# A change to a kernel

A Trainium2 kernel in raw Bass. Each change is traced through the code before it is run; then its result is given, and at the end why.

## The inputs

From the reference program:

~~~python
D_MODEL = 1024
BATCH = 1
SEQ = 256
DEPTH = 2
HEAD_DIM = 64
A_HEADS = 4
A_KV_HEADS = 2
A_GROUP = A_HEADS // A_KV_HEADS
A_WINDOW = 128
B_HEADS = 4
B_Q_RANK = 256
B_KV_RANK = 128
B_NOPE = 64
B_ROPE = 32
B_V = HEAD_DIM
ROPE_THETA = 10000.0
C_HEADS = 8
C_KV_HEADS = 2
C_GROUP = C_HEADS // C_KV_HEADS
C_CMP_BLOCK = 32
C_CMP_STRIDE = 16
C_CMP_HIDDEN = 128
C_SEL_BLOCK = 64
C_SEL_TOP = 16
C_WINDOW = 512
Q_BLOCK = 128
SEL_Q_BLOCK = 64
D_FF = 4096
N_EXPERTS = 8
TOP_K = 2
D_FF_EXPERT = 3584
NORM_EPS = 1e-6
NEG_INF = -1e30
A_Q_COLS = A_HEADS * HEAD_DIM
A_KV_COLS = A_KV_HEADS * HEAD_DIM
C_Q_COLS = C_HEADS * HEAD_DIM
C_KV_COLS = C_KV_HEADS * HEAD_DIM
C_GATE_COLS = C_HEADS * 3
IN_SPLITS = (A_Q_COLS, A_KV_COLS, A_KV_COLS, B_Q_RANK, B_KV_RANK, B_ROPE, C_Q_COLS,
             C_KV_COLS, C_KV_COLS, C_KV_COLS, C_KV_COLS, C_KV_COLS, C_KV_COLS, C_GATE_COLS)
N_IN = sum(IN_SPLITS)
MIX_WIDTH = A_HEADS * HEAD_DIM + B_HEADS * B_V + C_HEADS * HEAD_DIM
~~~

The reference program's inputs, by name, type and shape:

~~~text
x: float32 [1, 256, 1024]
positions: int32 [1, 256]
w_in: float32 [2, 1024, 2232]
a_sinks: float32 [2, 4]
g_cq: float32 [2, 256]
w_uq: float32 [2, 256, 384]
g_ckv: float32 [2, 128]
w_ukv: float32 [2, 128, 512]
c_w1_k: float32 [2, 32, 64, 128]
c_w2_k: float32 [2, 128, 64]
c_pe_k: float32 [2, 32, 64]
c_w1_v: float32 [2, 32, 64, 128]
c_w2_v: float32 [2, 128, 64]
c_pe_v: float32 [2, 32, 64]
g_oa: float32 [2, 256]
g_ob: float32 [2, 256]
g_oc: float32 [2, 512]
w_o: float32 [2, 1024, 1024]
g_pre_mix: float32 [2, 1024]
g_post_mix: float32 [2, 1024]
g_pre_ffn: float32 [2, 1024]
g_post_ffn: float32 [2, 1024]
ffn_w_gate: float32 [1, 1024, 4096]
ffn_w_up: float32 [1, 1024, 4096]
ffn_w_down: float32 [1, 4096, 1024]
moe_router: float32 [1, 1024, 8]
moe_w_gate: float32 [1, 8, 1024, 3584]
moe_w_up: float32 [1, 8, 1024, 3584]
moe_w_down: float32 [1, 8, 3584, 1024]
~~~

## The kernel

This version passes the check below. Parts that the changes do not touch are left out, as marked.

~~~python
from contextlib import ExitStack
import numpy as np
import concourse.bass as bass
from concourse import mybir
ALU = mybir.AluOpType
ACT = mybir.ActivationFunctionType
F32 = mybir.dt.float32
BF16 = mybir.dt.bfloat16
F32R = mybir.dt.float32r
I32 = mybir.dt.int32
AX_X = mybir.AxisListType.X
P = 128
D = 1024
S = 256
NT = S // P
DEPTH = 2
KD = D // P
EPS = 1e-6
HEAD = 64
A_HEADS, A_KV, A_WINDOW = 4, 2, 128
B_HEADS, B_QR, B_KVR, B_NOPE, B_ROPE = 4, 256, 128, 64, 32
C_HEADS, C_KV = 8, 2
CMP_BLOCK, CMP_STRIDE = 32, 16
N_CMP = (S - CMP_BLOCK) // CMP_STRIDE + 1
D_FF, D_FFE, N_EXP = 4096, 3584, 8
N_IN = 2232
QK_SCALE = HEAD ** -0.5
# ... lines 28 to 36 left out
PIECE = 2048
RING = 6
SPLITS = 3
FCH = 512
ECH = D_FFE // FCH
# ... lines 42 to 49 stand in the diff
MOE_AT = MIXER_AT[1] + N_MIXER
A_SLOPES = [2.0 ** (-8.0 * (i + 1) / A_HEADS) for i in range(A_HEADS)]
C_SLOPES = [2.0 ** (-8.0 * (i + 1) / C_HEADS) for i in range(C_HEADS)]
# ... lines 53 to 56 left out
CONSTS = [("ident", P), ("tri", P), ("iota", P), ("dist_a", SPAN), ("dist_c", SPAN), ("mask_b", SPAN),
          ("dist_cmp", NT * N_CMP), ("inv_freq", B_ROPE // 2), ("has_cmp", NT)]
# ... lines 59 to 64 left out
def constants():
# ... lines 66 to 68 left out
    cend = np.arange(N_CMP) * CMP_STRIDE + CMP_BLOCK - 1
# ... lines 70 to 84 left out
        self.sem, self.per_round = sem, per_round
    def at(self, rnd, k):
        return rnd * self.per_round + k
def decoder_kernel(nc, x_in, pos_in, consts_in, w, out):
    with ExitStack() as ctx:
        def sb(name, shape, dt=F32):
            return ctx.enter_context(nc.sbuf_tensor(name, shape, dt))
        def stage(name, per_round):
            return Stage(ctx.enter_context(nc.semaphore(name)), per_round)
        ps = ctx.enter_context(nc.psum_tensor("ps", [P, 8, 512], F32))
        def view(t, off, dims, p0=0, np_=P):
            pitch = 1
            for n in t.shape[1:]:
                pitch *= n
            return bass.AP(t, p0 * pitch + off, [[pitch, np_]] + [list(d) for d in dims])
        zone_at = -(-nc.sbuf_base // 32) * 32
        zone = sb("zone", [P, 16384])
        def split_view(name, off, dims):
            return nc.alloc_sbuf_tensor_at(name, [P] + dims, F32R, offset=zone_at + 4 * off)
        raw = sb("raw", [P, RING, PIECE])
# ... lines 105 to 111 left out
        w_uq = sb("w_uq", [P, 2, 384])
        w_ukv = sb("w_ukv", [P, 512])
        w2 = sb("w2", [P, 2, HEAD])
        pe_raw = sb("pe_raw", [16, 2, P])
        pe_t = sb("pe_t", [P, 2, 16])
# ... lines 117 to 120 left out
        g_cq = sb("g_cq", [P, DEPTH, 2])
        g_ckv = sb("g_ckv", [P, DEPTH])
# ... lines 123 to 130 left out
        kc_t = sb("kc_t", [P, 16])
        mean = sb("mean", [P, 8])
# ... lines 133 to 139 left out
        gate = sb("gate", [P, NT, 3 * C_HEADS])
# ... lines 141 to 159 left out
        HN, HT, FO = 0, 2048, 4096
        hn = zv(HN, NT, D)
# ... lines 162 to 170 left out
        Z = 6144
        aq_t = zv(Z, 2, S)
        akv = zv(Z + 512, 512)
# ... lines 174 to 176 left out
        KS, KW, XS, BL = Z + 2048, Z + 2560, Z + 3072, Z + 4096
        ksv = zv(KS, 512)
        kwv = zv(KW, 512)
        bl = zv(BL, NT, 416)
        CQN = BL + 832
        cqn_t = zv(CQN, 3, S)
        qn = zv(CQN + 768, NT, 256)
        kvb = zv(CQN + 1280, NT, 512)
        ROPE_IN = CQN + 2304
        ROPE_A, ROPE_B, ROPE_O = ROPE_IN + 320, ROPE_IN + 640, ROPE_IN + 960
        p_cmp = zv(ROPE_IN, 16, 32)
# ... lines 188 to 205 left out
        small_landed = stage("small_landed", 0)
# ... lines 207 to 230 left out
        proj_out_a = stage("proj_out_a", 7)
        proj_out_d = stage("proj_out_d", 6)
        lat_sq = stage("lat_sq", 4)
        lat_ready = stage("lat_ready", 1)
# ... lines 235 to 241 stand in the diff
        qk_out = stage("qk_out", 3)
        pe_turned = stage("pe_turned", 1)
        blk_ready = stage("blk_ready", 2)
# ... lines 245 to 296 left out
        y_ready = stage("y_ready", 0)
        scattered = stage("scattered", 0)
        added = stage("added", 0)
# ... lines 300 to 305 stand in the diff
            def load(n, r, src, k):
                if n >= RING or not isinstance(r, int):
                    wait_piece(sp, lo_ready, n - RING, r)
                width = src.shape[-1]
# ... lines 310 to 316 stand in the diff
                     [:, HALF_F * i:HALF_F * (i + 1), :], HALF_F)
            def up_pieces(n, r, wt, ch):
                for half in range(2):
                    load(n + half, r, wt.rearrange("(p k) (c n) -> c p k n", k=KD, n=FCH)[ch]
# ... lines 321 to 325 left out
            def w1_load(layer):
                if layer:
                    sp.wait_ge(hid_done.sem, hid_done.at(layer - 1, 2))
                for i, name in enumerate(("c_w1_k", "c_w1_v")):
                    sp.dma_start(w1[:, i, :].rearrange("p (a e) -> p a e", e=P),
                                 w[name][layer].rearrange("(a b) d e -> (b d) a e", b=2)).then_inc(w1_landed.sem, 16)
            def aux_loads(layer):
                if layer:
                    sp.wait_ge(ckv_done.sem, ckv_done.at(layer - 1, 2))
                    sp.wait_ge(latup_done.sem, latup_done.at(layer - 1, 4))
                for dst, src in (
                    (w_uq[:, :, :], w["w_uq"][layer].rearrange("(p k) n -> p k n", k=2)),
                    (w_ukv[:, :], w["w_ukv"][layer]),
                    (w2[:, 0, :], w["c_w2_k"][layer]),
# ... lines 340 to 411 left out
        def _(pool):
            chain = [0]
            def to_rstd(a, n, stage_in, count, stage_out):
                pool.wait_ge(stage_in.sem, count)
                chain[0] += 1
                pool.tensor_scalar(var[:, a:a + n], mean[:, a:a + n], EPS, None, ALU.add).then_inc(pool_chain.sem, 1)
# ... lines 418 to 434 left out
        def _(pe):
            ident = c("ident")
# ... lines 437 to 440 left out
            def piece_view(n, off, dims):
                at = n % SPLITS * PIECE + off
                return view(w_hi, at, dims), view(w_lo, at, dims)
            def turn_h(b):
                for t in range(NT):
                    pe.wait_ge(hn_ready.sem, hn_ready.at(b, t + 1))
                    for half in range(2):
                        for k in range(4):
                            last = pe.transpose(ps[:, 2 * t + half, k * P:(k + 1) * P],
                                                view(zone, HN + t * D + 4 * half + k, [[KD, P]]), ident)
                        last.then_inc(hn_turned.sem, 1)
            def project(layer):
                def begin(i):
                    wait_piece(pe, lo_ready, MIXER_AT[layer] + i, 0)
# ... lines 455 to 461 stand in the diff
                                      k == 0, k == KD - 1)
                    return last
                def token_major(bank, col, i, a, n, t):
                    for k in range(KD):
                        last = passes(ps[:, bank, col:col + n],
                                      (h_hi[:, k, t * P:(t + 1) * P], h_lo[:, k, t * P:(t + 1) * P]),
                                      wcols(i, k, a, n), k == 0, k == KD - 1)
                    return last
                def keys_values(bank, i):
                    feature_major(bank, 0, i, 0)
                    for t in range(NT):
# ... lines 473 to 515 stand in the diff
                    for t in range(NT):
                        last = pe.transpose(ps[:, 3, k * S + t * P:k * S + (t + 1) * P],
# ... lines 518 to 535 stand in the diff
                    pe.wait_ge(blk_ready.sem, blk_ready.at(layer, i + 1))
                    for a in range(16):
                        last = pe.matmul(ps[:, 6, 32 * i:32 * i + 30],
# ... lines 539 to 544 stand in the diff
                        last = pe.transpose(ps[:, 3, pair * S + t * P:pair * S + (t + 1) * P],
                                            qn[:, t, pair * P:(pair + 1) * P], ident)
                last.then_inc(qk_turned.sem, 1)
# ... lines 548 to 554 stand in the diff
                    for t in range(NT):
                        last = pe.transpose(ps[:, 7, i * S + t * P:i * S + (t + 1) * P],
                                            zone[:, ROPE_O + i * S + t * P:ROPE_O + i * S + (t + 1) * P], ident)
# ... lines 558 to 573 stand in the diff
                        last = pe.matmul(ps[:, 6 + g, (t * 4 + j) * 16:(t * 4 + j) * 16 + N_CMP],
# ... lines 575 to 580 stand in the diff
                    n, r = slice(64 * half, 64 * half + 64), slice(32 * h, 32 * h + 32)
                    return ([(qn_t[n, pair, :], kn_t[n, pair, :]), (qkr_t[r, 0, :], qkr_t[r, 1, :])],
                            lambda t: kvb[:, t, 256 + h * HEAD:256 + (h + 1) * HEAD])
                g, j = divmod(h, 2 if kind == "A" else 4)
                q = aq_t if kind == "A" else cq_t
                kv = {"A": akv, "S": ksv, "W": kwv}[kind]
                n = slice(64 * g, 64 * g + 64)
                return ([(q[n, j, :], kv[n, 0:S])],
                        lambda t: kv[:, S + t * P + g * HEAD:S + t * P + (g + 1) * HEAD])
            def o_place(kind, h, t):
                if kind in "AB":
                    return ps[:, 4 + (kind == "B"), t * 256 + h * HEAD:t * 256 + (h + 1) * HEAD]
                return ps[:, (6 if kind == "S" else 4) + t, h * HEAD:(h + 1) * HEAD]
            def attention(layer):
                pe.wait_ge(cs_exp.sem, cs_exp.at(layer, 1))
                for t in range(NT):
                    for g in range(2):
                        last = pe.transpose(ps[:, 2, (2 * t + g) * P:(2 * t + g + 1) * P],
                                            view(zone, ROPE_IN + (t * 8 + 4 * g) * 32, [[1, P]]), ident)
# ... lines 600 to 779 left out
                expert(base + N_EXP - 1, True)
            pe.wait_ge(con_landed.sem, 16)
            pe.wait_ge(setup_done.sem, 2)
# ... lines 783 to 789 stand in the diff
                if layer % 2 == 0:
                    dense()
                else:
# ... lines 793 to 800 left out
        def _(act):
            for i, name in enumerate(("g_pre_mix", "g_pre_ffn")):
                act.dma_start(view(g_pre, i * KD, [[2 * KD, DEPTH], [1, KD]]),
                              w[name].rearrange("l (p k) -> p l k", k=KD)).then_inc(gpre_landed.sem, 16)
            act.dma_start(con[:, :], consts_in).then_inc(con_landed.sem, 16)
            def small(dst, src):
                act.dma_start(dst, src).then_inc(small_landed.sem, 16)
            for t in range(NT):
                small(pos_i[:, t:t + 1], pos_in[0, t * P:(t + 1) * P].rearrange("(p o) -> p o", o=1))
            for name, p0, n in (("g_oa", 0, 32), ("g_ob", 32, 32), ("g_oc", 64, 64)):
                small(g_out[p0:p0 + n, :, :], w[name].rearrange("l (p k) -> p l k", k=KD))
            small(g_cq[:, :, :], w["g_cq"].rearrange("l (p k) -> p l k", k=2))
            for layer in range(DEPTH):
                small(g_ckv[:, layer:layer + 1], w["g_ckv"][layer].rearrange("(p o) -> p o", o=1))
            small(sinks[:, :, :], bass.AP(w["a_sinks"].tensor, 0, [[0, P], [1, DEPTH * A_HEADS]]))
            small(router[:, :, :], w["moe_router"][0].rearrange("(p k) e -> p k e", k=KD))
            def square_mean(dst, src, junk, width):
                return act.activation(junk, src, ACT.Square, scale=float(width) ** -0.5, accum_out=dst)
            def split(n, r, words=PIECE):
                act.wait_ge(slot_landed[n % RING].sem, r * 16 + 16 * (n // RING + 1))
                if n >= SPLITS or not isinstance(r, int):
                    wait_piece(act, piece_used, n - SPLITS, r)
                act.activation(w_hi[:, n % SPLITS, 0:words], raw[:, n % RING, 0:words], ACT.Copy
# ... lines 824 to 830 stand in the diff
                    act.wait_ge(gained.sem, gained.at(b, i + 1))
                    act.activation(dst[:, 4 * half:4 * half + 4, t * P:(t + 1) * P],
                                   ps[:, i, :].rearrange("p (k n) -> p k n", k=4), ACT.Copy).then_inc(hi.sem, 1)
            def pre_norm(b):
                for t in range(NT):
                    if b == 0:
                        act.wait_ge(x_landed.sem, 16 * NT)
                    else:
                        act.wait_ge(x_updated.sem, x_updated.at(b - 1, t + 1))
                    square_mean(mean[:, t:t + 1], x[:, t, :], hn[:, t, :], D).then_inc(pre_sq.sem, 1)
            def post_norm(b, src):
                for t in range(NT):
                    square_mean(mean[:, t:t + 1], src(t), hn[:, t, :], D).then_inc(post_sq.sem, 1)
            def mixer(layer):
                def copied(i):
# ... lines 846 to 900 stand in the diff
                        act.wait_ge(max_ready.sem, max_ready.at(layer, j + 1))
                        act.activation(sc_sb[:, j % 5, 0:P], sc_sb[:, j % 5, 0:P], ACT.Exp, bias=nmax[:, j, 0:1],
                                       accum_out=rsum[:, j, 0:1])
                        act.activation(sc_sb[:, j % 5, P:SPAN], sc_sb[:, j % 5, P:SPAN], ACT.Exp, bias=nmax[:, j, 1:2],
                                       accum_out=rsum[:, j, 1:2]).then_inc(probs_ready.sem, 1)
                    if j == 5:
                        act.wait_ge(sink_arg.sem, sink_arg.at(layer, 1))
                        act.activation(sink_e[:, :, :], sink_e[:, :, :], ACT.Exp).then_inc(sink_exp.sem, 1)
                    i = j - 3
                    if i >= 0 and i < NJ and i % 2 == 0:
# ... lines 911 to 913 left out
                        act.activation(pt[:, 0, :], ps[:, 2, 0:SPAN], ACT.Copy).then_inc(pt_ready_a.sem, 1)
                    if j in (8, 12, 16):
                        split(w_o_at + (j - 8) // 4, 0)
                act.wait_ge(o_out.sem, o_out.at(layer, 4))
                for t in range(NT):
                    for g, (a, n) in enumerate(((0, 256), (256, 256), (512, 512))):
                        square_mean(mean[:, 3 * t + g:3 * t + g + 1], o_all[:, t, a:a + n], hn[:, t, a:a + n], n
# ... lines 921 to 932 left out
            def split_act(step, tiles):
                act.wait_ge(act_turned.sem, step)
                act.activation(act_hi[:, 0:tiles, :], ps[:, 2:2 + tiles, :], ACT.Copy).then_inc(acthi_ready.sem, 1)
# ... lines 936 to 945 left out
            for layer in range(DEPTH):
# ... lines 947 to 965 left out
                else:
                    act.wait_ge(route_arg.sem, 1)
                    act.activation(rt[:, 10, 0:2], rt[:, 9, 0:2], ACT.Exp).then_inc(route_exp.sem, 1)
# ... lines 969 to 974 left out
            def expert(e, last_one):
# ... lines 976 to 985 left out
                act.activation(y_sb, ps[:, 4:6, :], ACT.Copy).then_inc(y_ready.sem, 1)
# ... lines 987 to 1018 left out
        def _(dve):
            chain = [0]
            def link(ins):
                chain[0] += 1
                ins.then_inc(dve_chain.sem, 1)
                dve.wait_ge(dve_chain.sem, chain[0])
            def rest(n, r, words=PIECE):
                wait_piece(dve, hi_ready, n, r)
                dve.tensor_tensor(w_lo[:, n % SPLITS, 0:words], raw[:, n % RING, 0:words],
                                  w_hi[:, n % SPLITS, 0:words].bitcast(F32), ALU.subtract).then_inc(lo_ready.sem, 1)
# ... lines 1029 to 1045 left out
            def pre_norm(b, pieces):
                for t in range(NT):
                    dve.wait_ge(pre_rstd.sem, pre_rstd.at(b, t + 1))
                    dve.tensor_scalar(hn[:, t, :], x[:, t, :], rstd[:, t:t + 1], None, ALU.mult
                                      ).then_inc(hn_ready.sem, 1)
                for n, words in pieces:
                    rest(n, 0, words)
                rest_rows(hn_turned, h_gained, hhi_ready, h_ready, h_lo, h_hi, g_pre, b)
            def post_norm(b, src):
                dve.wait_ge(gpost_landed.sem, gpost_landed.at(b, 16))
                for t in range(NT):
                    dve.wait_ge(post_rstd.sem, post_rstd.at(b, t + 1))
                    hv = hn[:, t, :].rearrange("p (n c) -> p n c", n=2)
                    link(dve.scalar_tensor_tensor(out=hv, in0=src(t), scalar=rstd[:, t:t + 1],
                                                  in1=g_post[:, :].rearrange("p (n c) -> p n c", n=2),
                                                  op0=ALU.mult, op1=ALU.mult))
                    dve.tensor_tensor(x[:, t, :], x[:, t, :], hn[:, t, :], ALU.add).then_inc(x_updated.sem, 1)
            def mixer(layer):
# ... lines 1064 to 1104 stand in the diff
                        last = dve.tensor_tensor(view(zone, HN + i * 480 + g * 15, [[30, 16], [1, 15]]),
# ... lines 1106 to 1129 stand in the diff
                                    view(ps, bank * 512 + 64, [[96, 4], [1, 32]])).then_inc(latup_out.sem, 1)
                    link(dve.tensor_copy(view(zone, ROPE_IN + t * 160 + 128, [[1, 32]]), bl[:, t, 384:416]))
                    rope_in = view(zone, ROPE_IN + t * 160, [[32, 5], [16, 2], [1, 16]])
                    cos = view(sincos, 32 + t * 16, [[0, 5], [0, 2], [1, 16]])
                    sin = view(sincos, t * 16, [[0, 5], [0, 2], [1, 16]])
                    dve.tensor_tensor(view(zone, ROPE_A + t * 160, [[32, 5], [16, 2], [1, 16]]), rope_in, cos, ALU.mult)
                    link(dve.tensor_tensor(view(zone, ROPE_B + t * 160, [[32, 5], [16, 2], [1, 16]]), rope_in, sin,
                                           ALU.mult))
                    for half, op in ((0, ALU.subtract), (1, ALU.add)):
                        dve.tensor_tensor(view(zone, ROPE_O + t * P + half * 16, [[32, 4], [1, 16]]),
                                          view(zone, ROPE_A + t * 160 + half * 16, [[32, 4], [1, 16]]),
                                          view(zone, ROPE_B + t * 160 + (1 - half) * 16, [[32, 4], [1, 16]]), op)
                        last = dve.tensor_tensor(view(zone, ROPE_O + S + t * P + half * 16, [[32, 4], [1, 16]]),
                                                 view(zone, ROPE_A + t * 160 + 128 + half * 16, [[0, 4], [1, 16]]),
                                                 view(zone, ROPE_B + t * 160 + 128 + (1 - half) * 16, [[0, 4], [1, 16]]),
# ... lines 1145 to 1166 stand in the diff
                    last = dve.scalar_tensor_tensor(out=view(zone, ROPE_IN + h * 32, [[256, NT], [1, N_CMP]]),
                                                    in0=c("dist_cmp").rearrange("p (t n) -> p t n", t=NT),
                                                    scalar=C_SLOPES[h],
                                                    in1=view(ps, (6 + h // 4) * 512 + h % 4 * 16, [[64, NT], [1, N_CMP]]),
                                                    op0=ALU.mult, op1=ALU.add)
                link(last)
# ... lines 1173 to 1178 stand in the diff
                        if first:
                            a, _ = COL["has_cmp"]
                            link(dve.scalar_tensor_tensor(out=gscale[:, t, :], in0=r(t), scalar=con[:, a + t:a + t + 1],
                                                          in1=g, op0=ALU.mult, op1=ALU.mult))
                        else:
                            link(dve.tensor_tensor(gscale[:, t, :], r(t), g, ALU.mult))
                    for t in range(NT):
                        src = ps[:, (4 if branch == 2 else 6) + t, :].rearrange("p (h d) -> p h d", h=8)
                        fac = view(gscale, t * 8, [[1, 8], [0, HEAD]])
                        dst = o_all[:, t, 512:1024]
                        if first:
                            last = dve.tensor_tensor(dst.rearrange("p (h d) -> p h d", h=8), src, fac, ALU.mult)
                        else:
                            link(dve.tensor_tensor(c_tmp.rearrange("p (h d) -> p h d", h=8), src, fac, ALU.mult))
                            last = dve.tensor_tensor(dst, dst, c_tmp, ALU.add)
# ... lines 1194 to 1196 left out
                def copy_o(kind, j0):
                    for t in range(NT):
                        bank, col = (4, 0) if kind == "A" else (5, 256)
                        last = dve.tensor_tensor(o_all[:, t, col:col + 256].rearrange("p (h d) -> p h d", h=4),
                                                 ps[:, bank, t * 256:(t + 1) * 256].rearrange("p (h d) -> p h d", h=4),
# ... lines 1202 to 1298 left out
            def rotary_setup():
                link(dve.tensor_copy(pos_f[:, :], pos_i[:, :]))
                dve.tensor_scalar(neg_sinks[:, :, :], sinks[:, :, :], -1.0, None, ALU.mult)
                for t in range(NT):
                    for i in range(2):
                        last = dve.tensor_scalar(ang[:, i, t, :], c("inv_freq"), pos_f[:, t:t + 1], None, ALU.mult)
                link(last)
                dve.tensor_scalar(turns[:, 0, :, :], ang[:, 0, :, :], 1.0 / TWO_PI, None, ALU.mult)
                link(dve.tensor_scalar(turns[:, 1, :, :], ang[:, 1, :, :], 1.0 / TWO_PI, 0.25, ALU.mult, ALU.add))
                link(dve.tensor_scalar(turns[:, :, :, :], turns[:, :, :, :], ROUND, None, ALU.add))
                link(dve.tensor_scalar(turns[:, :, :, :], turns[:, :, :, :], ROUND, None, ALU.subtract))
                a2, t2 = (v[:, :, :, :].rearrange("p a t n -> p (a t n)") for v in (ang, turns))
                for part in (PI_1, PI_2, PI_3):
                    link(dve.scalar_tensor_tensor(out=a2, in0=t2, scalar=-part, in1=a2, op0=ALU.mult, op1=ALU.add))
                link(dve.tensor_scalar(ang[:, 1, :, :], ang[:, 1, :, :], float(np.pi / 2), None, ALU.add))
                dve.tensor_scalar(a2, a2, SIN_MAX, -SIN_MAX, ALU.min, ALU.max).then_inc(sin_ready.sem, 1)
# ... lines 1315 to 1353 left out
            def expert(e, ei, last_one):
                r = e * ECH
                for t in range(NT):
                    dve.tensor_scalar(sel_w[:, t, :], c("iota"), rt[:, 6, bass.ds(ei + t * 8, 1)],
                                      rt[:, 5, bass.ds(ei + t * 8, 1)], ALU.is_equal, ALU.mult).then_inc(selw_ready.sem, 1)
# ... lines 1359 to 1375 left out
                for i in range(4):
# ... lines 1377 to 1379 left out
                    dve.tensor_tensor(f, f, ps[:, 6 + n, :], ALU.add).then_inc(added.sem, 1)
# ... lines 1381 to 1395 left out
            def moe_pass(base):
                r, step = base * ECH, base * ECH + DCH + 1
                select(0)
                if base:
                    for i in range(3):
                        rest(MOE_AT + i, r)
                take_gathered(base)
                for i in (3, 4, 5):
                    rest(MOE_AT + i, r)
                product(MOE_AT + 3, r, step, 1)
                rest(MOE_AT + 6, r)
                rest_act(step, 1)
                for i in (7, 8, 9):
                    rest(MOE_AT + i, r)
                with dve.Fori(base, base + N_EXP - 1) as e:
                    expert(e, e - base if base else e, False)
                expert(base + N_EXP - 1, N_EXP - 1, True)
            setup()
# ... lines 1414 to 1420 stand in the diff
                if layer % 2 == 0:
                    for i in (3, 4, 5):
                        rest(DENSE_AT + i, 0)
                    product(DENSE_AT + 3, 0, 1, NT)
                    rest(DENSE_AT + 6, 0)
                    rest_act(1, NT)
                    for i in (7, 8, 9):
                        rest(DENSE_AT + i, 0)
# ... lines 1429 to 1438 left out
            with dve.If(more > 0):
                dve.tensor_scalar(rt[:, 6, :], rt[:, 6, :], -float(P), None, ALU.add).then_inc(slots_shifted.sem, 1)
# ... lines 1441 to 1444 left out
N_SMALL = NT + 3 + 1 + DEPTH + 2
# ... lines 1446 to 1463 left out
~~~

## The check

Each version is built for the chip and then run in the instruction-level simulator with its race detector on. The run must end, and the outputs must be finite and agree with the reference within bounds. A version can fail by a data race, a semaphore race, a deadlock, NaN or inf, wrong values, a read of memory that it has not written, or a refusal by the build. The simulator fills memory that was never written with NaN and refuses most reads of bytes that still belong to an earlier tile.

## Change 1, to the kernel above

~~~diff
--- before.py
+++ after.py
@@ -42,8 +42,10 @@
 DCH = D_FF // FCH
 HALF_K = PIECE // FCH
 HALF_F = PIECE // D
-W_IN_CUTS = (0, 256, 512, 768, 928, 1184, 1440, 1696, 1952, 2208, N_IN)
-N_W_IN = len(W_IN_CUTS) - 1
+(LATENT_A, LATENT_B, CMP_IN, A_Q, A_KEYS, C_Q0, C_Q1, SEL_KEYS, WIN_KEYS, GATES) = range(10)
+W_IN_COLS = ((512, 768), (768, 928), (1440, 1696), (0, 256), (256, 512), (928, 1184), (1184, 1440),
+             (1696, 1952), (1952, 2208), (2208, N_IN))
+N_W_IN = len(W_IN_COLS)
 N_MIXER = N_W_IN + KD // HALF_F
 MIXER_AT = (0, N_MIXER + 6 * DCH)
 DENSE_AT = N_MIXER
@@ -235,7 +237,7 @@
         lat_turned = stage("lat_turned", 2)
         latt_ready = stage("latt_ready", 2)
         latup_done = stage("latup_done", 4)
-        latup_out = stage("latup_out", 4)
+        latup_out = stage("latup_out", 2)
         kv_out = stage("kv_out", 2)
         qk_ready = stage("qk_ready", 1)
         qk_turned = stage("qk_turned", 3)
@@ -300,6 +302,7 @@
         dve_chain = stage("dve_chain", 0)
         def wait_piece(eng, stage_, n, r):
             eng.wait_ge(stage_.sem, r * RING + (n + 1))
+        LAT_KV_BANKS = (7, 2)
         block = ctx.enter_context(nc.Block())
         @block.sync
         def _(sp):
@@ -310,7 +313,7 @@
                 sp.dma_start(raw[:, n % RING, 0:k * width].rearrange("p (k n) -> p k n", k=k), src
                              ).then_inc(slot_landed[n % RING].sem, 16)
             def w_in_piece(layer, i):
-                a, b = W_IN_CUTS[i], W_IN_CUTS[i + 1]
+                a, b = W_IN_COLS[i]
                 load(MIXER_AT[layer] + i, 0, w["w_in"][layer].rearrange("(p k) n -> p k n", k=KD)[:, :, a:b], KD)
             def w_o_piece(layer, i):
                 load(MIXER_AT[layer] + N_W_IN + i, 0, w["w_o"][layer].rearrange("(p k) n -> p k n", k=KD)
@@ -455,7 +458,7 @@
                 def end(last):
                     last.then_inc(piece_used.sem, 1)
                 def wcols(i, k, a, n):
-                    return piece_view(MIXER_AT[layer] + i, k * (W_IN_CUTS[i + 1] - W_IN_CUTS[i]) + a, [[1, n]])
+                    return piece_view(MIXER_AT[layer] + i, k * (W_IN_COLS[i][1] - W_IN_COLS[i][0]) + a, [[1, n]])
                 def feature_major(bank, col, i, a):
                     for k in range(KD):
                         last = passes(ps[:, bank, col:col + S], wcols(i, k, a, P), (h_hi[:, k, :], h_lo[:, k, :]),
@@ -473,43 +476,19 @@
                         last = token_major(bank, S + t * P, i, P, P, t)
                     return last
                 pe.wait_ge(h_ready.sem, h_ready.at(2 * layer, 4))
-                begin(0)
-                for j in range(2):
-                    last = feature_major(0, j * S, 0, j * P)
-                end(last)
-                begin(1)
-                end(keys_values(1, 1))
-                for i, col, n in ((2, 0, 256), (3, 256, 160)):
+                for i, col, n in ((LATENT_A, 0, 256), (LATENT_B, 256, 160)):
                     begin(i)
                     for t in range(NT):
                         last = token_major(2 + t, col, i, 0, n, t)
                     end(last)
-                for g in range(2):
-                    begin(4 + g)
+                for i, bank in ((CMP_IN, 6), (A_Q, 0)):
+                    begin(i)
                     for j in range(2):
-                        last = feature_major(4 + g, j * S, 4 + g, j * P)
+                        last = feature_major(bank, j * S, i, j * P)
                     end(last)
-                begin(6)
-                for j in range(2):
-                    last = feature_major(6, j * S, 6, j * P)
-                end(last)
-                begin(7)
-                pe.wait_ge(proj_out_a.sem, proj_out_a.at(layer, 1))
-                end(keys_values(0, 7))
-                begin(8)
-                pe.wait_ge(proj_out_d.sem, proj_out_d.at(layer, 1))
-                end(keys_values(1, 8))
-                begin(9)
-                pe.wait_ge(proj_out_a.sem, proj_out_a.at(layer, 2))
-                for t in range(NT):
-                    last = token_major(2, t * 24, 9, 0, 24, t)
-                end(last)
-            def prepare(layer):
-                pe.wait_ge(proj_out_a.sem, proj_out_a.at(layer, 4))
-                pe.wait_ge(proj_out_d.sem, proj_out_d.at(layer, 4))
                 pe.wait_ge(aux_landed.sem, aux_landed.at(layer + 1, 0))
                 for i in range(2):
-                    last = pe.transpose(ps[:, 4, i * 16:(i + 1) * 16], pe_raw[:, i, :], ident[0:16, 0:16])
+                    last = pe.transpose(ps[:, 7, i * 16:(i + 1) * 16], pe_raw[:, i, :], ident[0:16, 0:16])
                 last.then_inc(pe_turned.sem, 1)
                 pe.wait_ge(lat_ready.sem, lat_ready.at(layer, 1))
                 for k in range(2):
@@ -518,18 +497,18 @@
                                             view(zone, BL + t * 416 + k, [[2, P]]), ident)
                 last.then_inc(lat_turned.sem, 1)
                 for t in range(NT):
-                    last = pe.transpose(ps[:, 5, t * P:(t + 1) * P], bl[:, t, 256:384], ident)
+                    last = pe.transpose(ps[:, 2, t * P:(t + 1) * P], bl[:, t, 256:384], ident)
                 last.then_inc(lat_turned.sem, 1)
+                begin(A_KEYS)
+                end(keys_values(1, A_KEYS))
                 pe.wait_ge(latt_ready.sem, latt_ready.at(layer, 2))
-                pe.wait_ge(proj_out_d.sem, proj_out_d.at(layer, 6))
-                pe.wait_ge(proj_out_a.sem, proj_out_a.at(layer, 7))
                 for t in range(NT):
                     for k in range(2):
-                        last = pe.matmul(ps[:, (7, 0)[t], 0:384], cqn_t[:, k, t * P:(t + 1) * P], w_uq[:, k, :],
+                        last = pe.matmul(ps[:, 4 + t, 0:384], cqn_t[:, k, t * P:(t + 1) * P], w_uq[:, k, :],
                                          start=(k == 0), stop=(k == 1))
                     last.then_inc(latup_done.sem, 1)
                 for t in range(NT):
-                    pe.matmul(ps[:, 1 + t, :], cqn_t[:, 2, t * P:(t + 1) * P], w_ukv[:, :],
+                    pe.matmul(ps[:, LAT_KV_BANKS[t], :], cqn_t[:, 2, t * P:(t + 1) * P], w_ukv[:, :],
                               start=True, stop=True).then_inc(latup_done.sem, 1)
                 pe.wait_ge(w1_landed.sem, w1_landed.at(layer, 32))
                 for i in range(2):
@@ -539,6 +518,12 @@
                                          w1[:, i, a * P:(a + 1) * P],
                                          blk[:, i, a * 30:(a + 1) * 30], start=(a == 0), stop=(a == 15))
                     last.then_inc(hid_done.sem, 1)
+                for g in range(2):
+                    begin(C_Q0 + g)
+                    pe.wait_ge(latup_out.sem, latup_out.at(layer, g + 1))
+                    for j in range(2):
+                        last = feature_major(4 + g, j * S, C_Q0 + g, j * P)
+                    end(last)
                 pe.wait_ge(qk_ready.sem, qk_ready.at(layer, 1))
                 for pair in range(2):
                     for t in range(NT):
@@ -548,7 +533,7 @@
                 pe.wait_ge(kv_out.sem, kv_out.at(layer, 2))
                 for pair in range(2):
                     for t in range(NT):
-                        last = pe.transpose(ps[:, 5, pair * S + t * P:pair * S + (t + 1) * P],
+                        last = pe.transpose(ps[:, 2, pair * S + t * P:pair * S + (t + 1) * P],
                                             kvb[:, t, pair * P:(pair + 1) * P], ident)
                 last.then_inc(qk_turned.sem, 1)
                 for i in range(2):
@@ -558,16 +543,21 @@
                 last.then_inc(qk_turned.sem, 1)
                 pe.wait_ge(gelu_ready.sem, gelu_ready.at(layer, 1))
                 for g in range(2):
-                    last = pe.matmul(ps[64 * g:64 * g + 64, 4, 64:64 + N_CMP], w2[:, 0, :],
+                    last = pe.matmul(ps[64 * g:64 * g + 64, 6, 64:64 + N_CMP], w2[:, 0, :],
                                      hid[:, 0, g * 15:g * 15 + 15], start=True, stop=True)
                 last.then_inc(ckv_done.sem, 1)
                 for i in range(4):
                     for g in range(2):
-                        last = pe.matmul(ps[32 * i:32 * i + N_CMP, 4, 128 + g * HEAD:128 + (g + 1) * HEAD],
+                        last = pe.matmul(ps[32 * i:32 * i + N_CMP, 6, 128 + g * HEAD:128 + (g + 1) * HEAD],
                                          hid[:, 0, 32 + g * 15:32 + g * 15 + 15], w2[:, 1, :], start=True, stop=True)
                 last.then_inc(ckv_done.sem, 1)
+                begin(SEL_KEYS)
+                pe.wait_ge(proj_out_a.sem, proj_out_a.at(layer, 3))
+                end(keys_values(0, SEL_KEYS))
                 pe.wait_ge(ckv_out.sem, ckv_out.at(layer, 1))
                 pe.wait_ge(qk_out.sem, qk_out.at(layer, 3))
+                pe.wait_ge(proj_out_a.sem, proj_out_a.at(layer, 5))
+                pe.wait_ge(proj_out_d.sem, proj_out_d.at(layer, 5))
                 for t in range(NT):
                     for h in range(C_HEADS):
                         g, j = divmod(h, 4)
@@ -575,6 +565,14 @@
                                          cq_t[64 * g:64 * g + 64, j, t * P:(t + 1) * P],
                                          kc_t[64 * g:64 * g + 64, 0:N_CMP], start=True, stop=True)
                 last.then_inc(cs_done.sem, 1)
+                begin(WIN_KEYS)
+                end(keys_values(1, WIN_KEYS))
+                begin(GATES)
+                for t in range(NT):
+                    last = token_major(4, t * 24, GATES, 0, 24, t)
+                end(last)
+                pe.wait_ge(proj_out_a.sem, proj_out_a.at(layer, 7))
+                pe.wait_ge(proj_out_d.sem, proj_out_d.at(layer, 6))
             def operands(kind, h):
                 if kind == "B":
                     half, pair = h % 2, h // 2
@@ -783,7 +781,6 @@
             for layer in range(DEPTH):
                 turn_h(2 * layer)
                 project(layer)
-                prepare(layer)
                 attention(layer)
                 output_projection(layer)
                 turn_h(2 * layer + 1)
@@ -824,7 +821,7 @@
                                ).then_inc(hi_ready.sem, 1)
             def split_w_in(layer, *pieces):
                 for i in pieces:
-                    split(MIXER_AT[layer] + i, 0, KD * (W_IN_CUTS[i + 1] - W_IN_CUTS[i]))
+                    split(MIXER_AT[layer] + i, 0, KD * (W_IN_COLS[i][1] - W_IN_COLS[i][0]))
             def split_rows(gained, hi, dst, b):
                 for i in range(4):
                     t, half = divmod(i, 2)
@@ -846,55 +843,59 @@
                     wait_piece(act, piece_used, MIXER_AT[layer] + i, 0)
                 split_w_in(layer, 0, 1, 2)
                 split_rows(h_gained, hhi_ready, h_hi, 2 * layer)
-                copied(0)
+                split_w_in(layer, 3)
+                copied(LATENT_B)
+                act.activation(bl[:, 0, :], ps[:, 2, 0:416], ACT.Copy).then_inc(proj_out_a.sem, 1)
+                act.wait_ge(proj_out_a.sem, proj_out_a.at(layer, 1))
+                act.wait_ge(proj_out_d.sem, proj_out_d.at(layer, 1))
+                for t in range(NT):
+                    square_mean(mean[:, 2 * t:2 * t + 1], bl[:, t, 0:256], hn[:, t, 0:256], 256).then_inc(lat_sq.sem, 1)
+                    square_mean(mean[:, 2 * t + 1:2 * t + 2], bl[:, t, 256:384], hn[:, t, 256:384], 128
+                                ).then_inc(lat_sq.sem, 1)
+                split_w_in(layer, 4)
+                copied(CMP_IN)
+                for g in range(2):
+                    last = act.activation(view(zone, XS + g * S, [[512, 2], [1, S]], 0, 64),
+                                          ps[64 * g:64 * g + 64, 6, :].rearrange("p (i n) -> p i n", i=2), ACT.Copy)
+                last.then_inc(proj_out_a.sem, 1)
+                split_w_in(layer, 5)
+                copied(A_Q)
                 for h in range(A_HEADS):
                     g, j = divmod(h, 2)
                     last = act.activation(aq_t[64 * g:64 * g + 64, j, :],
                                           ps[64 * (h % 2):64 * (h % 2) + 64, 0, (h // 2) * S:(h // 2 + 1) * S],
                                           ACT.Copy, scale=QK_SCALE)
                 last.then_inc(proj_out_a.sem, 1)
-                split_w_in(layer, 3, 4, 5)
-                copied(3)
-                act.activation(bl[:, 0, :], ps[:, 2, 0:416], ACT.Copy).then_inc(proj_out_a.sem, 1)
-                act.wait_ge(proj_out_a.sem, proj_out_a.at(layer, 2))
-                act.wait_ge(proj_out_d.sem, proj_out_d.at(layer, 2))
-                split_w_in(layer, 6)
-                for t in range(NT):
-                    square_mean(mean[:, 2 * t:2 * t + 1], bl[:, t, 0:256], hn[:, t, 0:256], 256).then_inc(lat_sq.sem, 1)
-                    square_mean(mean[:, 2 * t + 1:2 * t + 2], bl[:, t, 256:384], hn[:, t, 256:384], 128
-                                ).then_inc(lat_sq.sem, 1)
+                split_w_in(layer, 6, 7)
                 if layer == 0:
                     act.wait_ge(sin_ready.sem, 1)
                     act.activation(sincos[:, :, :, :], ang[:, :, :, :], ACT.Sin).then_inc(sin_done.sem, 1)
-                for g in range(2):
-                    copied(4 + g)
+                for t in range(NT):
+                    act.wait_ge(latup_done.sem, latup_done.at(layer, 3 + t))
+                    act.activation(view(zone, CQN + 1280 + t * 512, [[64, 4], [256, 2], [1, 64]]),
+                                   ps[:, LAT_KV_BANKS[t], :].rearrange("p (h i d) -> p h i d", h=4, i=2), ACT.Copy
+                                   ).then_inc(kv_out.sem, 1)
+                split_w_in(layer, 8)
+                def even_queries(g):
+                    copied(C_Q0 + g)
                     act.activation(view(zone, Z + 1024, [[512, 2], [1, S]], 64 * g, 64),
                                    ps[0:64, 4 + g, :].rearrange("p (j n) -> p j n", j=2), ACT.Copy, scale=QK_SCALE
                                    ).then_inc(proj_out_a.sem, 1)
-                    split_w_in(layer, 7 + g)
-                copied(6)
-                for g in range(2):
-                    last = act.activation(view(zone, XS + g * S, [[512, 2], [1, S]], 0, 64),
-                                          ps[64 * g:64 * g + 64, 6, :].rearrange("p (i n) -> p i n", i=2), ACT.Copy)
-                last.then_inc(proj_out_a.sem, 1)
-                split_w_in(layer, 9)
-                copied(7)
-                act.activation(ksv, ps[:, 0, :], ACT.Copy).then_inc(proj_out_a.sem, 1)
-                copied(9)
-                act.activation(gate[:, :, :], ps[:, 2, 0:48].rearrange("p (t n) -> p t n", t=NT), ACT.Exp, scale=-1.0
-                               ).then_inc(proj_out_a.sem, 1)
-                for t in range(NT):
-                    act.wait_ge(latup_done.sem, latup_done.at(layer, 3 + t))
-                    act.activation(view(zone, CQN + 1280 + t * 512, [[64, 4], [256, 2], [1, 64]]),
-                                   ps[:, 1 + t, :].rearrange("p (h i d) -> p h i d", h=4, i=2), ACT.Copy
-                                   ).then_inc(kv_out.sem, 1)
+                even_queries(0)
                 act.wait_ge(gelu_arg.sem, gelu_arg.at(layer, 1))
                 act.activation(hid[:, 2, 0:62], hid[:, 1, 0:62], ACT.Exp, scale=-GELU_C).then_inc(gelu_exp.sem, 1)
-                for i, bank in ((0, 3), (1, 5), (2, 7)):
+                even_queries(1)
+                split_w_in(layer, 9)
+                for i, bank in ((0, 3), (1, 2), (2, 7)):
                     act.wait_ge(qk_turned.sem, qk_turned.at(layer, i + 1))
                     act.activation(zv(QN_T + 512 * i, 512), ps[:, bank, :], ACT.Copy).then_inc(qk_out.sem, 1)
+                copied(SEL_KEYS)
+                act.activation(ksv, ps[:, 0, :], ACT.Copy).then_inc(proj_out_a.sem, 1)
                 act.wait_ge(cs_arg.sem, cs_arg.at(layer, 1))
                 act.activation(p_cmp[:, :, 0:N_CMP], p_cmp[:, :, 0:N_CMP], ACT.Exp).then_inc(cs_exp.sem, 1)
+                copied(GATES)
+                act.activation(gate[:, :, :], ps[:, 4, 0:48].rearrange("p (t n) -> p t n", t=NT), ACT.Exp, scale=-1.0
+                               ).then_inc(proj_out_a.sem, 1)
                 w_o_at = MIXER_AT[layer] + N_W_IN
                 for j in range(NJ + 3):
                     if j < NJ:
@@ -1064,41 +1065,31 @@
                 def projected(i):
                     wait_piece(dve, piece_used, MIXER_AT[layer] + i, 0)
                 def rest_w_in(i):
-                    rest(MIXER_AT[layer] + i, 0, KD * (W_IN_CUTS[i + 1] - W_IN_CUTS[i]))
+                    rest(MIXER_AT[layer] + i, 0, KD * (W_IN_COLS[i][1] - W_IN_COLS[i][0]))
                 rest_w_in(2)
-                if layer == 0:
-                    dve.wait_ge(small_landed.sem, 16 * N_SMALL)
-                    rotary_setup()
                 rest_w_in(3)
-                projected(1)
-                dve.tensor_copy(akv, ps[:, 1, :]).then_inc(proj_out_d.sem, 1)
-                rest_w_in(4)
-                rest_w_in(5)
-                projected(3)
+                projected(LATENT_B)
                 dve.tensor_copy(bl[:, 1, :], ps[:, 3, 0:416]).then_inc(proj_out_d.sem, 1)
-                rest_w_in(6)
-                for g in range(2):
-                    projected(4 + g)
-                    dve.tensor_scalar(view(zone, Z + 1024 + 256, [[512, 2], [1, S]], 64 * g, 64),
-                                      ps[64:128, 4 + g, :].rearrange("p (j n) -> p j n", j=2), QK_SCALE, None, ALU.mult
-                                      ).then_inc(proj_out_d.sem, 1)
-                    rest_w_in(7 + g)
                 dve.wait_ge(lat_rstd.sem, lat_rstd.at(layer, 1))
                 for t in range(NT):
                     for i, (a, n) in enumerate(((0, 256), (256, 128))):
                         last = dve.tensor_scalar(bl[:, t, a:a + n], bl[:, t, a:a + n], rstd[:, 2 * t + i:2 * t + i + 1],
                                                  None, ALU.mult)
                 last.then_inc(lat_ready.sem, 1)
-                rest_w_in(9)
-                dve.wait_ge(pe_turned.sem, pe_turned.at(layer, 1))
-                link(dve.tensor_copy(pe_t[:, :, :], ps[:, 4, 0:32].rearrange("p (i a) -> p i a", i=2)))
-                projected(6)
-                dve.wait_ge(proj_out_a.sem, proj_out_a.at(layer, 5))
+                rest_w_in(4)
+                projected(CMP_IN)
+                dve.wait_ge(proj_out_a.sem, proj_out_a.at(layer, 2))
                 for g in range(2):
                     last = dve.tensor_copy(view(zone, XS + g * S, [[512, 2], [1, 255]], 64, 64),
                                            view(ps, 6 * 512 + 1, [[256, 2], [1, 255]], 64 * g, 64))
                 last.then_inc(proj_out_d.sem, 1)
-                dve.wait_ge(proj_out_d.sem, proj_out_d.at(layer, 5))
+                rest_w_in(5)
+                if layer == 0:
+                    dve.wait_ge(small_landed.sem, 16 * N_SMALL)
+                    rotary_setup()
+                dve.wait_ge(pe_turned.sem, pe_turned.at(layer, 1))
+                link(dve.tensor_copy(pe_t[:, :, :], ps[:, 7, 0:32].rearrange("p (i a) -> p i a", i=2)))
+                dve.wait_ge(proj_out_d.sem, proj_out_d.at(layer, 2))
                 dve.wait_ge(lat_sq.sem, lat_sq.at(layer, 4))
                 for i in range(2):
                     for g in range(2):
@@ -1106,24 +1097,21 @@
                                                  view(zone, XS + i * 512 + g * 256, [[2, 16], [16, 15]]),
                                                  view(pe_t, i * 16, [[1, 16], [0, 15]]), ALU.add)
                     last.then_inc(blk_ready.sem, 1)
-                for i, (bank, n) in enumerate(((3, 2), (5, 1))):
-                    dve.wait_ge(lat_turned.sem, lat_turned.at(layer, i + 1))
-                    if i == 0:
-                        dve.tensor_tensor(cqn_t[:, 0:2, :], ps[:, 3, :].rearrange("p (k n) -> p k n", k=2),
-                                          view(g_cq, layer * 2, [[1, 2], [0, S]]), ALU.mult).then_inc(latt_ready.sem, 1)
-                    else:
-                        dve.tensor_scalar(cqn_t[:, 2, :], ps[:, 5, 0:S], g_ckv[:, layer:layer + 1], None, ALU.mult
-                                          ).then_inc(latt_ready.sem, 1)
-                projected(8)
-                dve.tensor_copy(kwv, ps[:, 1, :]).then_inc(proj_out_d.sem, 1)
-                dve.wait_ge(proj_out_a.sem, proj_out_a.at(layer, 7))
-                link(dve.tensor_scalar(gate[:, :, :], gate[:, :, :], 1.0, None, ALU.add))
-                link(dve.reciprocal(gate[:, :, :], gate[:, :, :]))
+                dve.wait_ge(lat_turned.sem, lat_turned.at(layer, 1))
+                dve.tensor_tensor(cqn_t[:, 0:2, :], ps[:, 3, :].rearrange("p (k n) -> p k n", k=2),
+                                  view(g_cq, layer * 2, [[1, 2], [0, S]]), ALU.mult).then_inc(latt_ready.sem, 1)
+                dve.wait_ge(lat_turned.sem, lat_turned.at(layer, 2))
+                dve.tensor_scalar(cqn_t[:, 2, :], ps[:, 2, 0:S], g_ckv[:, layer:layer + 1], None, ALU.mult
+                                  ).then_inc(latt_ready.sem, 1)
+                rest_w_in(6)
+                projected(A_KEYS)
+                dve.tensor_copy(akv, ps[:, 1, :]).then_inc(proj_out_d.sem, 1)
+                rest_w_in(7)
                 if layer == 0:
                     dve.wait_ge(sin_done.sem, 1)
                 for t in range(NT):
                     dve.wait_ge(latup_done.sem, latup_done.at(layer, t + 1))
-                    bank = (7, 0)[t]
+                    bank = 4 + t
                     dve.tensor_copy(view(zone, CQN + 768 + t * 256, [[64, 4], [1, 64]]),
                                     view(ps, bank * 512, [[96, 4], [1, 64]]))
                     dve.tensor_copy(view(zone, ROPE_IN + t * 160, [[32, 4], [1, 32]]),
@@ -1145,22 +1133,31 @@
                                                  op)
                 last.then_inc(qk_ready.sem, 1)
                 dve.wait_ge(qk_ready.sem, qk_ready.at(layer, 1))
-                link(dve.memset(p_cmp, 0.0))
                 dve.wait_ge(hid_done.sem, hid_done.at(layer, 2))
                 link(dve.tensor_copy(hid[:, 0, 0:62], ps[:, 6, 0:62]))
                 link(dve.tensor_tensor(hid[:, 1, 0:62], hid[:, 0, 0:62], hid[:, 0, 0:62], ALU.mult))
                 link(dve.tensor_scalar(hid[:, 1, 0:62], hid[:, 1, 0:62], 0.044715, 1.0, ALU.mult, ALU.add))
                 dve.tensor_tensor(hid[:, 1, 0:62], hid[:, 1, 0:62], hid[:, 0, 0:62], ALU.mult).then_inc(gelu_arg.sem, 1)
+                link(dve.memset(p_cmp, 0.0))
+                rest_w_in(8)
+                def odd_queries(g):
+                    projected(C_Q0 + g)
+                    dve.tensor_scalar(view(zone, Z + 1024 + 256, [[512, 2], [1, S]], 64 * g, 64),
+                                      ps[64:128, 4 + g, :].rearrange("p (j n) -> p j n", j=2), QK_SCALE, None, ALU.mult
+                                      ).then_inc(proj_out_d.sem, 1)
+                odd_queries(0)
                 dve.wait_ge(gelu_exp.sem, gelu_exp.at(layer, 1))
                 link(dve.tensor_scalar(hid[:, 2, 0:62], hid[:, 2, 0:62], 1.0, None, ALU.add))
                 link(dve.reciprocal(hid[:, 3, 0:62], hid[:, 2, 0:62]))
                 dve.tensor_tensor(hid[:, 0, 0:62], hid[:, 0, 0:62], hid[:, 3, 0:62], ALU.mult
                                   ).then_inc(gelu_ready.sem, 1)
+                odd_queries(1)
+                rest_w_in(9)
                 dve.wait_ge(ckv_done.sem, ckv_done.at(layer, 2))
-                dve.tensor_copy(kc_t[:, 0:N_CMP], ps[:, 4, 64:64 + N_CMP])
+                dve.tensor_copy(kc_t[:, 0:N_CMP], ps[:, 6, 64:64 + N_CMP])
                 for i in range(4):
                     last = dve.tensor_copy(v_cmp[32 * i:32 * i + N_CMP, :, HEAD * i:HEAD * (i + 1)],
-                                           ps[32 * i:32 * i + N_CMP, 4, 128:256].rearrange("p (g d) -> p g d", g=2))
+                                           ps[32 * i:32 * i + N_CMP, 6, 128:256].rearrange("p (g d) -> p g d", g=2))
                 last.then_inc(ckv_out.sem, 1)
                 dve.wait_ge(cs_done.sem, cs_done.at(layer, 1))
                 for h in range(C_HEADS):
@@ -1173,6 +1170,11 @@
                 link(dve.tensor_reduce(cmax[:, :], p_cmp[:, :, 0:N_CMP], AX_X, ALU.max, negate=True))
                 dve.tensor_tensor(p_cmp[:, :, 0:N_CMP], p_cmp[:, :, 0:N_CMP], view(cmax, 0, [[1, 16], [0, N_CMP]]), ALU.add
                                   ).then_inc(cs_arg.sem, 1)
+                projected(WIN_KEYS)
+                dve.tensor_copy(kwv, ps[:, 1, :]).then_inc(proj_out_d.sem, 1)
+                dve.wait_ge(proj_out_a.sem, proj_out_a.at(layer, 7))
+                link(dve.tensor_scalar(gate[:, :, :], gate[:, :, :], 1.0, None, ALU.add))
+                link(dve.reciprocal(gate[:, :, :], gate[:, :, :]))
                 def gated(branch, r, first):
                     for t in range(NT):
                         g = view(gate, t * 24 + branch, [[3, 8]])
@@ -1414,7 +1416,7 @@
             dve.wait_ge(con_landed.sem, 16)
             dve.wait_ge(gpre_landed.sem, 32)
             for layer in range(DEPTH):
-                pre_norm(2 * layer, [(MIXER_AT[layer] + i, PIECE) for i in range(2)])
+                pre_norm(2 * layer, [(MIXER_AT[layer] + i, KD * (W_IN_COLS[i][1] - W_IN_COLS[i][0])) for i in range(2)])
                 mixer(layer)
                 b0 = (DENSE_AT, MOE_AT)[layer]
                 pre_norm(2 * layer + 1, [(b0 + 2, PIECE)])
~~~

### Trace

1. Hunks in order.
 - `W_IN_CUTS` becomes `W_IN_COLS`, ten pieces in a new order.
 - `latup_out` goes from 4 to 2 per round.
 - `LAT_KV_BANKS = (7, 2)` is new.
 - SP load bounds and PE `wcols` use `W_IN_COLS`.
 - PE: `prepare` is merged into `project`. Banks: latents 2/3, CMP_IN 6, A_Q 0, pe transpose 7, latent transposes 3 and 2, A_KEYS 1, up-projection 4/5 and 7/2, C_Q 4/5, key transposes 2, compressed keys and values 6, SEL_KEYS 0, scores 6/7, WIN_KEYS 1, GATES 4.
 - ACT `mixer`: splits, copies and `proj_out_a` increments reordered.
 - DVE `mixer`: rests, copies, rotary setup, gelu, p_cmp memset and gates reordered; `pre_norm` word counts are computed.

2. Do the columns match? IN_SPLITS cumulate to 256, 384, 512, 768, 896, 928, 1440, then six of 128 to 2208, then 2232. The latents are 512–768 and 768–928, CMP_IN is 1440–1696, selected keys are 1696–1952, window keys 1952–2208. All ten ranges tile 0–2232 once. Widths agree across load, split, rest and `wcols`. Piece 1 is 8*160 = 1280 words, and `pre_norm` now passes 1280, matching what ACT splits. Full PIECE there would have touched unwritten words, and the last hunk avoids that.

3. Piece counters. PE calls `end` in order 0,1 (latents), 2, 3, 4, 5, 6, 7, 8, 9. ACT splits 0,1,2, 3, 4, 5, 6,7, 8, 9. DVE rests 0,1, 2, 3, 4, 5, 6, 7, 8, 9. Each counter rises in index order, so `wait_piece` at n+1 means piece n.

4. `proj_out_a`: bl0 =1, CMP =2, A_Q =3, even queries 4 and 5, ksv 6, gate 7. `proj_out_d`: bl1 =1, XS 2, akv 3, odd queries 4 and 5, kwv 6. Totals 7 and 6 match the stages. PE waits a3 before bank 0 is reused, a5/d5 before banks 4 and 1 are reused, a7/d6 at the end.

5. Does `latup_out` at 2 fit? The DVE loop over t increments once per t, so 2 per layer. PE waits `latup_out.at(layer, g + 1)`: 1, 2 in layer 0 and 3, 4 in layer 1. A stage of 4 would have made layer 1 wait for 5 and 6 with 4 in all; 2 is right.

6. Deadlock, early part. ACT split(3) needs piece 0 used. PE piece 0 needs `h_ready`, fed by `split_rows` before split(3), and lo 0 from `pre_norm`. DVE rest(3) follows hi 3. ACT waits a1 and d1; d1 comes after DVE `projected(LATENT_B)`, whose lo 1 is already made. DVE waits `lat_rstd`, fed by lat_sq from ACT before split(4). PE meanwhile runs 2 and 3 with lo 2 and lo 3 ready. No cycle.

7. Deadlock, middle. ACT split(7) needs piece 4 used. PE reaches A_KEYS after aux, `lat_ready`, and lo 4, which DVE makes before its `pe_turned` wait. `rest_w_in(6)` needs only hi 6, after piece 3. DVE's `sin_done` wait in layer 0 follows rest(7); ACT gives Sin right after split(7), and `sin_ready` came earlier. ACT `kv_out` waits latup_done 3 and 4, which PE gives without latup_out. ACT split(8) needs piece 5, which needs latup_out 1, from DVE before any rest(8).

8. Deadlock, late. DVE rest(8) comes after gelu_arg; ACT split(8) precedes even_queries(0). ACT waits gelu_arg after even_queries(0), and DVE waits gelu_exp after odd_queries(0). ACT even_queries(1) needs piece 6, with lo 6 long made. ACT split(9) precedes the qk copies; PE's ckv needs gelu_ready, given before DVE rest(9). PE needs ckv_out and qk_out 3, then cs_done; DVE gives cs_arg, ACT cs_exp; PE runs WIN_KEYS and GATES with lo 8 and 9 made. DVE waits a7 after kwv. It drains.

9. Can SP still feed this? `aux_landed` is now needed before lo 6. Loads through piece 11 need lo at most 5, so aux loads placed by then are safe; placed behind piece 12 they would close a cycle. The SP call order is in the omitted lines, so this is undecided here.

10. PSUM bank 7. The pe transpose fills columns 0–31. DVE copies them under `link`, before latt_ready. PE waits latt_ready 2 before the KV matmul into bank 7. ACT's reading ends at kv_out 1; PE waits kv_out 2 before transposing rope into bank 7. Scores into bank 7 wait qk_out 3.

11. Bank 2. ACT's bl0 read is ordered through lat_sq, lat_rstd and lat_ready before PE's transpose. DVE's read ends at latt_ready 2 before the KV matmul t=1. ACT's read ends at kv_out 2 before key transposes, and ACT now reads bank 2 in `((0, 3), (1, 2), (2, 7))`, matching. Attention's transposes into bank 2 follow the qk_out 3 wait.

12. Bank 6. The CMP copies: DVE waits a2 before reading it, so ACT and DVE do not meet there. PE's hidden matmuls wait blk_ready, after a2 and d2. Columns 30 and 31 read by `ps[:, 6, 0:62]` hold finite CMP_IN data. The compressed matmuls at 64–78 and 128–255 wait gelu_ready, after DVE copied hid out under `link`. DVE reads them after ckv_done 2, and scores wait ckv_out. Each group uses start=True and finishes before the next, so cleared written-bits harm nothing.

13. Banks 4/5. Up-projections are read by DVE up to latup_out; the first copy of each t stands before the incrementing one on the strict FIFO engine. Even and odd queries read partitions 0–63 and 64–127, different quadrants, which the Trainium skill's PSUM page states do not collide. GATES in bank 4 come after a5/d5; attention's use follows a7. Bank 1: akv gives d3, and WIN_KEYS follows the d5 wait.

14. h_hi and h_lo now live longer: C_Q through GATES read them after qn, kvb, rope and QN_T are written. Do those overlap? BL = 10240, CQN = 11072, kvb ends at 13376, ROPE_O = 14336 and ends at 14848. HT starts at 2048 and Z = 6144. QN_T is left out; its 1536 words fit exactly in 14848–16384, which suggests that place but does not prove it. blk uses HN 0–959, under h. p_cmp is 13376–13887, outside ROPE_O, and its memset follows the qk_ready wait.

15. blk over hn junk: DVE waits lat_sq 4, and reads XS after a2 and d2. The largest XS index is 30+224 = 254, inside the 255 copied. bl[:, 1] is scaled by DVE after the round trip d1, ACT, Pool, so that same-engine read is ordered.

16. Moved reads: `rotary_setup` and the small_landed wait still precede g_cq and g_ckv uses. pe_t is linked before blk. gate is read after a7. kvb by PE after kv_out 2. ksv and kwv by PE after a7 and d6. New operands keep legal engines; GpSimd gets none from PSUM.

17. Nothing printed fails. The riskiest new access is the KV result in bank 2 followed by the key transposes; `pe.wait_ge(kv_out.sem, kv_out.at(layer, 2))` closes it. Open remainders are the SP order and the QN_T address, both in omitted lines. The forecast is a pass.

Verdict before the run: it passes the check (chance of passing: 80 in 100).

### Result

The version passed the check.

## Why change 1 passed

A near version read memory that it had not written, or went out of bounds:

~~~text
RuntimeError: Attempt to read data for sbuf tensor raw (id: 7) accessed memory that's partially uninitialized
~~~

From that version to this one:

~~~diff
--- before.py
+++ after.py
@@ -238,5 +238,5 @@
         latt_ready = stage("latt_ready", 2)
         latup_done = stage("latup_done", 4)
-        latup_out = stage("latup_out", 4)
+        latup_out = stage("latup_out", 2)
         kv_out = stage("kv_out", 2)
         qk_ready = stage("qk_ready", 1)
@@ -1417,5 +1417,5 @@
             dve.wait_ge(gpre_landed.sem, 32)
             for layer in range(DEPTH):
-                pre_norm(2 * layer, [(MIXER_AT[layer] + i, PIECE) for i in range(2)])
+                pre_norm(2 * layer, [(MIXER_AT[layer] + i, KD * (W_IN_COLS[i][1] - W_IN_COLS[i][0])) for i in range(2)])
                 mixer(layer)
                 b0 = (DENSE_AT, MOE_AT)[layer]
~~~

The change moves the 160-column latent piece from index 3 to index 1. Pieces 0 and 1 are the two whose low parts `pre_norm` makes. In the passing kernel both were 256 columns wide, 8 * 256 = 2048 words, so a fixed `PIECE` was exact. Now piece 1 is `(768, 928)`, 8 * 160 = 1280 words, and `load` writes only `k * width` words of its slot of `raw`.

The line that keeps this right is the new count `KD * (W_IN_COLS[i][1] - W_IN_COLS[i][0])`. It matches the load, `split_w_in` and `rest_w_in`.

The near version kept `PIECE`. Its `rest` for piece 1 in layer 0 asked for `raw[:, 1, 0:2048]`, with words 1280 to 2047 never written. The message names `raw` and "partially uninitialized" but gives no instruction. Of the two lines that differ, only the `pre_norm` call governs a read of `raw`, and the `latup_out` constant does not alter the layer 0 waits, so this `rest` is the reader. The rule is the check's own: no read of unwritten memory.

The near version also had `stage("latup_out", 4)`. With two increments a layer, the tensor engine's layer 1 waits would be for 5 and 6 while the count stops at 4: a deadlock, not run, because the read fails in layer 0. The value 2 makes those waits 3 and 4.

On a chip. No chip run of this version is shown, and a pass in the simulator leaves that open.

The trace in hindsight. The forecast was right. Step 2 decided it: it recounted 1280 words and said that full `PIECE` would touch unwritten words. Step 5 is right on `latup_out`.

Step 14 is false in "C_Q through GATES read them after qn, kvb, rope and QN_T are written". On the tensor queue both C_Q pieces stand before the `qk_turned` transposes, and the QN_T copies wait for those. Of the pieces, only WIN_KEYS and GATES are sure to come after, through the `qk_out` wait.

Steps 9 and 14 rested on left-out lines, the load order and the QN_T address. The pass settles both for the simulator. Step 17 named bank 2 as riskiest; the near run shows the word count in `pre_norm` as a place that broke.

To carry over. When pieces of unequal width are reordered, recount the words at every consumer of each index, including a call outside the reordered function that used a fixed full size. When a wait on a per-round semaphore is added, check its per-round constant against its increments in the second round.
